# Past forget-gate page gather moved from the decay phase onto the GpSimd queue alongside prompt attention

A Trainium2 kernel in raw Bass, reviewed for correctness before it was run.

## The reference

~~~python
import jax, jax.numpy as jnp
from jax import lax
import numpy as np
D_MODEL = 1024
BATCH = 1
SEQ = 512
DEPTH = 2
DEC_BATCH = 8
DEC_SEQ = 8
PAST_LEN = 2048
PAGE_SIZE = 128
N_A_LAYERS = DEPTH // 2
N_B_LAYERS = DEPTH - N_A_LAYERS
A_EXPAND = 128
A_HEADS = D_MODEL // A_EXPAND
A_DK = A_EXPAND
A_DV = D_MODEL // A_HEADS
A_CHUNK = 64
B_HEADS = 16
B_HEAD_DIM = D_MODEL // B_HEADS
Q_BLOCK = 128
D_FF = ((8 * D_MODEL // 3 + 255) // 256) * 256
RMS_EPS = 1e-6
MASK_VALUE = -1e30
MIN_F = 1e-30
kernel_name = 'hgrn2_fox_yoco_step'
F32 = jnp.float32
def rmsnorm(x, g):
    xf = x.astype(F32)
    y = xf * lax.rsqrt(jnp.mean(xf * xf, axis=-1, keepdims=True) + RMS_EPS)
    return (y * g.astype(F32)).astype(x.dtype)
def swiglu_ffn(x, g, w_gu, w_down):
    h = rmsnorm(x, g) @ w_gu
    a, b = jnp.split(h, 2, axis=-1)
    return (jax.nn.silu(a) * b) @ w_down
def gla_chunked(q, k, logf, v, s0):
    B, L, H, DK = q.shape
    DV = v.shape[-1]
    c = min(A_CHUNK, L)
    n = -(-L // c)
    pad = n * c - L
    if pad:
        pw = ((0, 0), (0, pad), (0, 0), (0, 0))
        q, k, logf, v = (jnp.pad(t, pw) for t in (q, k, logf, v))
    def chunks(t):
        return t.reshape(B, n, c, H, t.shape[-1]).transpose(1, 0, 3, 2, 4)
    causal = jnp.tril(jnp.ones((c, c), dtype=bool))[None, None, :, :, None]
    def step(S, inp):
        qc, kc, gc, vc = inp
        b = jnp.cumsum(gc, axis=2)
        diff = b[:, :, :, None, :] - b[:, :, None, :, :]
        decay = jnp.where(causal, jnp.exp(jnp.where(causal, diff, 0.0)), 0.0)
        att = jnp.sum(qc[:, :, :, None, :] * kc[:, :, None, :, :] * decay, axis=-1)
        o = jnp.einsum('bhts,bhsv->bhtv', att, vc) + jnp.einsum('bhtd,bhdv->bhtv', qc * jnp.exp(b), S)
        b_last = b[:, :, -1]
        S = jnp.exp(b_last)[..., None] * S + jnp.einsum(
            'bhsd,bhsv->bhdv', kc * jnp.exp(b_last[:, :, None, :] - b), vc)
        return S, o
    s_fin, o = lax.scan(step, s0, (chunks(q), chunks(k), chunks(logf), chunks(v)))
    o = o.transpose(1, 0, 3, 2, 4).reshape(B, n * c, H, DV)[:, :L]
    return o, s_fin
def hgrn2_mixer(x, s0, norm_g, w_in, lb, o_g, w_out):
    B, L, _ = x.shape
    kd = A_HEADS * A_DK
    vd = A_HEADS * A_DV
    h = rmsnorm(x, norm_g) @ w_in
    q, fz, inp, gate = jnp.split(h, [kd, 2 * kd, 2 * kd + vd], axis=-1)
    q = q.reshape(B, L, A_HEADS, A_DK).astype(F32)
    fz = fz.reshape(B, L, A_HEADS, A_DK).astype(F32)
    v = inp.reshape(B, L, A_HEADS, A_DV).astype(F32)
    lb = lb.reshape(A_HEADS, A_DK).astype(F32)
    f = lb + (1.0 - lb) * jax.nn.sigmoid(fz)
    logf = jnp.log(jnp.maximum(f, MIN_F))
    k = (1.0 - lb) * jax.nn.sigmoid(-fz)
    o, s_new = gla_chunked(q, k, logf, v, s0.astype(F32))
    o = rmsnorm(o, o_g).reshape(B, L, vd).astype(x.dtype) * jax.nn.silu(gate)
    return o @ w_out, s_new
def shared_kv(x, kv_g, w_kvf, b_f, k_g):
    B, L, _ = x.shape
    hd = B_HEADS * B_HEAD_DIM
    h = rmsnorm(x, kv_g) @ w_kvf
    k, v, fz = jnp.split(h, [hd, 2 * hd], axis=-1)
    k = rmsnorm(k.reshape(B, L, B_HEADS, B_HEAD_DIM), k_g)
    v = v.reshape(B, L, B_HEADS, B_HEAD_DIM)
    logf = jax.nn.log_sigmoid(fz.astype(F32) + b_f.astype(F32))
    return k, v, logf
def fox_attention(q, k, v, cq, ck, q_pos, k_pos):
    B, Lq, H, Dh = q.shape
    blk = min(Q_BLOCK, Lq)
    nb = -(-Lq // blk)
    pad = nb * blk - Lq
    if pad:
        q = jnp.pad(q, ((0, 0), (0, pad), (0, 0), (0, 0)))
        cq = jnp.pad(cq, ((0, 0), (0, pad), (0, 0)), mode='edge')
        q_pos = jnp.pad(q_pos, (0, pad), mode='edge')
    qb = q.reshape(B, nb, blk, H, Dh).transpose(1, 0, 2, 3, 4)
    cb = cq.reshape(B, nb, blk, H).transpose(1, 0, 3, 2)
    pb = q_pos.reshape(nb, blk)
    ckt = ck.transpose(0, 2, 1)
    scale = Dh ** -0.5
    def block(args):
        qi, ci, pi = args
        s = jnp.einsum('bqhd,bkhd->bhqk', qi, k).astype(F32) * scale
        s = s + ci[..., None] - ckt[:, :, None, :]
        s = jnp.where(k_pos[None, :] <= pi[:, None], s, MASK_VALUE)
        p = jax.nn.softmax(s, axis=-1).astype(v.dtype)
        return jnp.einsum('bhqk,bkhd->bqhd', p, v)
    o = lax.map(block, (qb, cb, pb))
    return o.transpose(1, 0, 2, 3, 4).reshape(B, nb * blk, H, Dh)[:, :Lq]
def run_trunk(x, a_states, past_k, past_v, past_logf,
              a_norm, a_w_in, a_lb_eff, a_onorm, a_w_out,
              kv_norm, w_kvf, b_f, k_norm,
              b_norm, b_wq, q_norm, b_wo,
              ffn_norm, w_gate_up, w_down):
    B, L, _ = x.shape
    past_len = 0 if past_k is None else past_k.shape[1]
    new_a = []
    for layer in range(DEPTH):
        if layer < N_A_LAYERS:
            o, s = hgrn2_mixer(x, a_states[layer], a_norm[layer], a_w_in[layer],
                               a_lb_eff[layer], a_onorm[layer], a_w_out[layer])
            new_a.append(s)
            x = x + o
        else:
            j = layer - N_A_LAYERS
            if j == 0:
                k_new, v_new, logf_new = shared_kv(x, kv_norm, w_kvf, b_f, k_norm)
                if past_k is None:
                    k_all, v_all = k_new, v_new
                    c_all = jnp.cumsum(logf_new, axis=1)
                else:
                    k_all = jnp.concatenate([past_k, k_new.astype(past_k.dtype)], axis=1)
                    v_all = jnp.concatenate([past_v, v_new.astype(past_v.dtype)], axis=1)
                    c_all = jnp.cumsum(jnp.concatenate([past_logf.astype(F32), logf_new], axis=1), axis=1)
                cq = c_all[:, past_len:]
                q_pos = past_len + jnp.arange(L, dtype=jnp.int32)
                k_pos = jnp.arange(past_len + L, dtype=jnp.int32)
            h = rmsnorm(x, b_norm[j])
            q = rmsnorm((h @ b_wq[j]).reshape(B, L, B_HEADS, B_HEAD_DIM), q_norm[j])
            o = fox_attention(q, k_all.astype(q.dtype), v_all.astype(q.dtype), cq, c_all, q_pos, k_pos)
            x = x + o.reshape(B, L, B_HEADS * B_HEAD_DIM) @ b_wo[j]
        x = x + swiglu_ffn(x, ffn_norm[layer], w_gate_up[layer], w_down[layer])
    return x, jnp.stack(new_a), k_new, v_new, logf_new
def setup_inputs(seed: int = 0) -> dict:
    key = jax.random.key(seed)
    ks = jax.random.split(key, 24)
    n_pages = PAST_LEN // PAGE_SIZE
    n_used = DEC_BATCH * n_pages
    n_pool = (5 * n_used + 3) // 4
    res = (2 * DEPTH) ** -0.5
    sd = D_MODEL ** -0.5
    def nrm(k, shape, s):
        return s * jax.random.normal(k, shape, F32)
    def gain(k, shape):
        return 1.0 + 0.05 * jax.random.normal(k, shape, F32)
    page_table = jax.random.permutation(ks[6], n_pool)[:n_used].reshape(DEC_BATCH, n_pages).astype(jnp.int32)
    return {
        'x_prompt': nrm(ks[0], (BATCH, SEQ, D_MODEL), 1.0),
        'x_sample': nrm(ks[1], (DEC_BATCH, DEC_SEQ, D_MODEL), 1.0),
        'state_hgrn': nrm(ks[2], (N_A_LAYERS, DEC_BATCH, A_HEADS, A_DK, A_DV), 0.5),
        'cache_k': nrm(ks[3], (n_pool, PAGE_SIZE, B_HEADS, B_HEAD_DIM), 1.0),
        'cache_v': nrm(ks[4], (n_pool, PAGE_SIZE, B_HEADS, B_HEAD_DIM), 1.0),
        'cache_logf': jax.nn.log_sigmoid(3.0 + jax.random.normal(ks[5], (n_pool, PAGE_SIZE, B_HEADS), F32)),
        'page_table': page_table,
        'a_norm': gain(ks[7], (N_A_LAYERS, D_MODEL)),
        'a_w_in': nrm(ks[8], (N_A_LAYERS, D_MODEL, 2 * A_HEADS * A_DK + 2 * A_HEADS * A_DV), sd),
        'a_lb': nrm(ks[9], (N_A_LAYERS, A_HEADS * A_DK), 0.5),
        'a_onorm': gain(ks[10], (N_A_LAYERS, A_DV)),
        'a_w_out': nrm(ks[11], (N_A_LAYERS, A_HEADS * A_DV, D_MODEL), sd * res),
        'kv_norm': gain(ks[12], (D_MODEL,)),
        'w_kvf': nrm(ks[13], (D_MODEL, 2 * B_HEADS * B_HEAD_DIM + B_HEADS), sd),
        'b_f': 3.0 + nrm(ks[14], (B_HEADS,), 0.1),
        'k_norm': gain(ks[15], (B_HEAD_DIM,)),
        'b_norm': gain(ks[16], (N_B_LAYERS, D_MODEL)),
        'b_wq': nrm(ks[17], (N_B_LAYERS, D_MODEL, B_HEADS * B_HEAD_DIM), sd),
        'q_norm': gain(ks[18], (N_B_LAYERS, B_HEAD_DIM)),
        'b_wo': nrm(ks[19], (N_B_LAYERS, B_HEADS * B_HEAD_DIM, D_MODEL), sd * res),
        'ffn_norm': gain(ks[20], (DEPTH, D_MODEL)),
        'w_gate_up': nrm(ks[21], (DEPTH, D_MODEL, 2 * D_FF), sd),
        'w_down': nrm(ks[22], (DEPTH, D_FF, D_MODEL), (D_FF ** -0.5) * res),
    }
def reference(x_prompt, x_sample, state_hgrn, cache_k, cache_v, cache_logf, page_table,
              a_norm, a_w_in, a_lb, a_onorm, a_w_out,
              kv_norm, w_kvf, b_f, k_norm,
              b_norm, b_wq, q_norm, b_wo,
              ffn_norm, w_gate_up, w_down):
    p = jax.nn.softmax(a_lb.astype(F32), axis=0)
    lb_eff = jnp.cumsum(p, axis=0) - p[:1]
    weights = (a_norm, a_w_in, lb_eff, a_onorm, a_w_out, kv_norm, w_kvf, b_f, k_norm,
               b_norm, b_wq, q_norm, b_wo, ffn_norm, w_gate_up, w_down)
    s0_prompt = jnp.zeros((N_A_LAYERS, x_prompt.shape[0], A_HEADS, A_DK, A_DV), F32)
    y_prompt, hgrn_prompt, k_prompt, v_prompt, logf_prompt = run_trunk(
        x_prompt, s0_prompt, None, None, None, *weights)
    db, n_pages = page_table.shape
    past_len = n_pages * cache_k.shape[1]
    past_k = cache_k[page_table].reshape(db, past_len, B_HEADS, B_HEAD_DIM)
    past_v = cache_v[page_table].reshape(db, past_len, B_HEADS, B_HEAD_DIM)
    past_logf = cache_logf[page_table].reshape(db, past_len, B_HEADS)
    y_sample, hgrn_sample, k_sample, v_sample, logf_sample = run_trunk(
        x_sample, state_hgrn, past_k, past_v, past_logf, *weights)
    return (y_prompt, y_sample, hgrn_prompt, k_prompt, v_prompt, logf_prompt,
            hgrn_sample, k_sample, v_sample, logf_sample)
_drawn_inputs = setup_inputs
def setup_inputs(seed=0):
    import zlib
    import numpy as np
    out = dict(_drawn_inputs(seed))
    spreads = {}
    factors = {'cache_logf': 2.934, 'a_onorm': 3.198, 'b_norm': 8.0, 'q_norm': 8.0}
    for name, (base, spread) in spreads.items():
        noise = np.random.default_rng([zlib.crc32(name.encode()), seed]).standard_normal(out[name].shape)
        drawn = base * np.exp(spread * noise) if base else spread * noise
        out[name] = __import__('jax').numpy.asarray(drawn.astype(out[name].dtype))
    for name, factor in factors.items():
        out[name] = (out[name] * factor).astype(out[name].dtype)
    return out
~~~

## The kernel before

This version passed the check below.

Parts that the change does not touch are left out, as marked.

~~~python
from contextlib import ExitStack
import numpy as np
import concourse.bass as bass
from concourse import mybir
F32 = mybir.dt.float32
F32R = mybir.dt.float32r
I32 = mybir.dt.int32
ACT = mybir.ActivationFunctionType
ALU = mybir.AluOpType
AX = mybir.AxisListType
P = 128
D = 1024
KD = D // P
SEQ = 512
NB, NQ = 8, 8
NS = NB * NQ
T = SEQ + NS
HALF = T // 2
H = 8
BH, DH = 16, 64
FF = 2816
KF = FF // P
PAGES, PAGE = 16, 128
PAST = PAGES * PAGE
EPS = 1e-6
MIN_F = 1e-30
MASK = -1e30
LEVELS = 7
SLEVELS = 3
LN_LIFT = 50
# ... lines 31 to 69 left out
class Core:
    def __init__(self, nc, stack):
        self.nc, self.stack, self.open = nc, stack, []
    def sb(self, stack, name, shape, dt=F32):
        return stack.enter_context(self.nc.sbuf_tensor(name, shape, dt))
    def sem(self, name):
        self.open.append(self.nc.alloc_semaphore(name=name))
# ... lines 77 to 83 left out
def load_inputs(k):
    nc, x = k.nc, k.xT
    with ExitStack() as st:
# ... lines 87 to 89 left out
        with nc.Block() as block:
            @block.sync
            def _(sp):
                sp.dma_start(rows[:, 0:4, :], k.x_prompt.rearrange("b (c p) d -> p (b c) d", p=P)).then_inc(xrows, 16)
                sp.dma_start(rows[0:NS, 4, :], k.x_sample.rearrange("b q d -> (b q) d")).then_inc(xrows, 16)
                for dst, src in k.const_loads:
                    sp.dma_start(dst, src, allow_slow_non_contiguous=True).then_inc(loaded, 16)
                sp.wait_ge(loaded, 16 * n_const)
            @block.tensor
            def _(pe):
                pe.wait_ge(loaded, 16 * n_const)
                pe.wait_ge(xrows, 32)
                for f in range(KD):
                    if f >= 2:
                        pe.wait_ge(stored, f - 1)
                    for c in range(4):
                        nc.tensor.transpose(k.ps[:, 2 * (f % 2), c * P:(c + 1) * P], rows[:, c, f * P:(f + 1) * P], k.ident[:])
# ... lines 107 to 109 left out
            def _(dve):
                for f in range(KD):
                    dve.wait_ge(turned, f + 1)
                    nc.vector.tensor_copy(x[:, f, 0:SEQ], k.ps[:, 2 * (f % 2), :])
                    nc.vector.tensor_copy(x[:, f, SEQ:T], k.ps[:, 2 * (f % 2) + 1, 0:NS]).then_inc(stored, 1)
def norm(k, name, gain):
    nc, x = k.nc, k.xT
    with ExitStack() as st:
# ... lines 118 to 122 left out
        with nc.Block() as block:
            @block.scalar
            def _(act):
                for f in range(KD):
                    if f >= 2:
                        act.wait_ge(summed, f - 1)
                    nc.scalar.activation(sq[:, f % 2, :], x[:, f, :], ACT.Square).then_inc(squared, 1)
                act.wait_ge(summed, KD)
                nc.scalar.activation(halves(rstd[:]), k.ps[:, 0:2, 0:HALF], ACT.Ln, scale=1.0 / KD,
                                     bias=k.eps[:, 0:1]).then_inc(logged, 1)
# ... lines 133 to 138 left out
            def _(pe):
                for f in range(KD):
                    pe.wait_ge(squared, f + 1)
                    for a in range(2):
                        mm = nc.tensor.matmul(k.ps[:, a, 0:HALF], k.mean[:], sq[:, f % 2, a * HALF:(a + 1) * HALF],
                                              start=f == 0, stop=f == KD - 1)
                    mm.then_inc(summed, 1)
            @block.vector
            def _(dve):
# ... lines 148 to 156 left out
def dense(k, name, weight, kt, chunks, ah, al, pairs, col_of, evacuate, swiglu=None):
# ... lines 158 to 164 left out
    with ExitStack() as st:
# ... lines 166 to 169 left out
        with nc.Block() as block:
            @block.sync
            def _(sp):
                sp.sem_inc(low, 2)
                with sp.Fori(0, pairs) as i:
                    for v in range(units):
                        u, c = divmod(v, chunks)
                        sp.wait_ge(low, i * units + v + 1)
                        sp.dma_start(wraw[:, v % 2, :, :], w[:, c * kt:(c + 1) * kt, bass.ds(col_of(i, u), P)]
                                     ).then_inc(loaded[v % 2], 16)
            @block.scalar
            def _(act):
# ... lines 182 to 184 left out
                with act.Fori(0, pairs) as i:
                    for v in range(units):
                        act.wait_ge(loaded[v % 2], (i * (units // 2) + v // 2) * 16 + 16)
                        act.wait_ge(used, i * units + v + 1)
                        act.activation(wh[:, v % 2, :, :], wraw[:, v % 2, :, :], ACT.Copy).then_inc(high, 1)
# ... lines 190 to 193 left out
            @block.gpsimd
            def _(pool):
                with pool.Fori(0, pairs) as i:
                    for v in range(units):
                        pool.wait_ge(high, i * units + v + 1)
                        pool.tensor_tensor(wl[:, v % 2, :, :], wraw[:, v % 2, :, :],
                                           wh[:, v % 2, :, :].bitcast(F32), ALU.subtract).then_inc(low, 1)
# ... lines 201 to 242 left out
def hgrn(k):
# ... lines 244 to 250 left out
    C = 5
    W = 2 * C
    N = H * C
    with ExitStack() as st:
# ... lines 255 to 267 left out
        S = sb("S", [P, 2, P])
# ... lines 269 to 310 left out
        with nc.Block() as block:
            @block.sync
            def _(sp):
# ... lines 314 to 318 left out
                def put(i, s):
# ... lines 320 to 324 left out
                    sp.dma_start(k.out["hgrn_sample"][0].rearrange("b h d v -> h d b v")[bass.ds(head, 1)]
                                 .rearrange("h d b v -> (h d) b v"), snew[:]).then_inc(e["stored"], 16)
                    sp.wait_ge(e["pstored"], head * 16 + 16)
                    sp.wait_ge(e["stored"], head * 16 + 16)
                    sp.sem_inc(e["free"], 1)
                sp.sem_inc(e["free"], 2)
# ... lines 331 to 339 left out
            def _(pe):
# ... lines 341 to 348 left out
                def sums(a):
# ... lines 350 to 356 left out
                    for bank, c0, c1 in cuts + [(0, w, w + 2 * n)]:
                        for n_, part in enumerate((lth, ltl)):
                            mm = pe.matmul(ps[:, bank, 0:c1 - c0], part[0:n, :], decay[0:n, c0:c1],
                                           start=n_ == 0, stop=n_ == 1)
                    mm.then_inc(e["summed"], 1)
                def score(a):
                    x, n = a.ex(), a.n
# ... lines 364 to 374 left out
                    pe.matmul(ps[0:n, 3 + at // 512, at % 512:at % 512 + n], kk[:, a.hs, a.cols], a.z(0),
                              start=True, stop=True).then_inc(e["scored"], 1)
                def advance(a):
                    n, vv, qq = a.n, vt[:, a.c, :], qd[:, a.s, :]
                    pe.wait_ge(e["attended"], a.done)
                    pe.wait_ge(e["keyrows"], a.done)
                    if not a.sample:
                        pe.matmul(ps[:, 7, 0:P], vv, att[:], start=True, stop=a.c == 0)
                        if a.c > 0:
                            pe.matmul(ps[:, 7, 0:P], S[:, a.hs], qq, start=False, stop=True)
                        pe.matmul(ps[:, 7, P:2 * P], kt[:], vv, start=True, stop=True).then_inc(e["read"], 1)
                        return
                    pe.matmul(ps[:, 7, 0:NS], vv[0:NS], att[0:NS, 0:NS], start=True, stop=True)
# ... lines 388 to 409 left out
            def _(act):
# ... lines 411 to 414 left out
                def logs(head, s):
                    act.wait_ge(e["lifted"], head + 1)
                    act.activation(lf[:, s, 0:T], f[:], ACT.Ln).then_inc(e["logged"], 1)
                def turn(a):
                    act.wait_ge(e["turned"], a.done)
                    act.activation(lth[0:a.n, :], ps[0:a.n, 6, 0:P], ACT.Copy).then_inc(e["high"], 1)
                    act.activation(vt[0:a.n, a.c, :], ps[0:a.n, 6, P:2 * P], ACT.Copy).then_inc(e["valued"], 1)
                def sums(a):
                    n = a.n
                    act.wait_ge(e["summed"], a.done)
                    act.activation(a.ex(), ps[:, 1:3, :].rearrange("p a n -> p (a n)")[:, 0:a.levels * n]
                                   .rearrange("p (l n) -> p l n", n=n), ACT.Exp)
# ... lines 427 to 462 left out
            @block.gpsimd
            def _(pool):
                def sums(a):
                    x, keys = a.ex(), kk[:, a.hs, a.cols]
                    if a.c == 0:
                        pool.wait_ge(e["scaled"], a.head + 1)
                    pool.wait_ge(e["decayed"], a.done)
                    for l in range(a.levels):
                        b = 1 << l
                        xv, kv = (r.rearrange("p (a r b) -> p a r b", r=2, b=b)[:, :, 0, :] for r in (x[:, l, :], keys))
                        pool.tensor_tensor(xv, xv, kv, ALU.mult)
                    dk = kd[:, a.s, 0:a.n]
                    pool.tensor_tensor(dk, dk, keys, ALU.mult).then_inc(e["keys"], 1)
                    if a.sample:
                        pool.wait_ge(e["valued"], a.done)
                        pool.wait_ge(e["free"], a.head + 2)
                        pool.tensor_tensor(vm[:], vt[0:NS, a.c, :].unsqueeze(1).broadcast_to([NS, NB, P]),
                                           k.batch[:].rearrange("p (b v) -> p b v", b=NB), ALU.mult).then_inc(e["vmasked"], 1)
                steps(pool, {"turn": none, "sum": sums, "score": none, "advance": none}, none, ("sum", "advance"))
            @block.vector
            def _(dve):
# ... lines 484 to 494 left out
                def logs(head, s):
                    dve.wait_ge(e["logged"], head + 1)
                    dve.scalar_tensor_tensor(lf[:, s, 0:T], tiny[:], -LN_LIFT * float(np.log(2.0)) / (2.0 ** LN_LIFT - 1.0),
                                             lf[:, s, 0:T], ALU.mult, ALU.add).then_inc(e["logf"], 1)
                def turn(a):
                    dve.wait_ge(e["high"], a.done)
# ... lines 501 to 564 left out
                dve.sem_inc(e["olow"], 1)
                dve.memset(lf[:, 0, T:T + NS], 0.0).then_inc(e["zero"], 1)
                dve.memset(lf[:, 1, T:T + NS], 0.0).then_inc(e["zero"], 1)
                dve.memset(v[:, :, T:T + NS], 0.0).then_inc(e["zero"], 1)
                dve.memset(kd[:], 0.0).then_inc(e["zero"], 1)
# ... lines 570 to 596 left out
def forget_values(k, xh, xl):
# ... lines 598 to 600 left out
    with ExitStack() as tmp:
# ... lines 602 to 608 left out
        with nc.Block() as block:
            @block.sync
            def _(sp):
                sp.dma_start(w[:], k.w["w_kvf"].rearrange("(k p) n -> p k n", p=P)[:, :, 2 * D:2 * D + BH]).then_inc(e["loaded"], 16)
                sp.dma_start(bf[:], k.w["b_f"].rearrange("(p o) -> p o", o=1), allow_slow_non_contiguous=True).then_inc(e["loaded"], 16)
                sp.dma_start(tri[:], k.w["c_tri"]).then_inc(e["loaded"], 16)
                sp.wait_ge(e["rows"], 1)
                sp.dma_start(k.out["logf_prompt"].rearrange("b (c p) h -> p (b c) h", p=P), lfrows[:, 0:4, :]).then_inc(e["stored"], 16)
                sp.dma_start(k.out["logf_sample"].rearrange("b q h -> (b q) h"), lfrows[0:NS, 4, :]).then_inc(e["stored"], 16)
                sp.wait_ge(e["c"], 2)
                sp.dma_start(k.cum_prompt.rearrange("s h n -> h s n"), c2[:]).then_inc(e["cstored"], 16)
                sp.wait_ge(e["stored"], 32)
                sp.wait_ge(e["cstored"], 16)
            @block.scalar
            def _(act):
                act.wait_ge(e["loaded"], 48)
                act.activation(wh[:], w[:], ACT.Copy).then_inc(e["high"], 1)
                act.wait_ge(e["summed"], 1)
                act.activation(halves(z[:]), ps[0:BH, 0:2, 0:HALF], ACT.Identity, bias=bf[:, 0:1]).then_inc(e["z"], 1)
                act.wait_ge(e["z"], 1)
# ... lines 629 to 637 left out
            def _(dve):
# ... lines 639 to 641 left out
                dve.wait_ge(e["ln"], 1)
                dve.scalar_tensor_tensor(lf[:], z[:], 0.0, ab[:], ALU.min, ALU.subtract).then_inc(e["logf"], 1)
                dve.wait_ge(e["turned"], 1)
                dve.tensor_copy(lfrows[:, 0:4, :], ps[:, 2, 0:4 * BH].rearrange("p (c h) -> p c h", c=4))
                dve.tensor_copy(lfrows[0:NS, 4, :], ps[0:NS, 2, 4 * BH:5 * BH]).then_inc(e["rows"], 1)
            @block.tensor
            def _(pe):
                pe.wait_ge(e["low"], 1)
                for t in range(KD):
                    for n, (wt, at) in enumerate(((wh, xh), (wh, xl), (wl, xh))):
                        for a in range(2):
                            mm = pe.matmul(ps[0:BH, a, 0:HALF], wt[:, t, :], at[:, t, a * HALF:(a + 1) * HALF],
                                           start=t == 0 and n == 0, stop=t == KD - 1 and n == 2)
                mm.then_inc(e["summed"], 1)
                pe.wait_ge(e["logf"], 1)
                for c in range(5):
# ... lines 658 to 661 left out
                for c in range(4):
                    for i in range(c + 1):
                        mm = pe.matmul(ps[0:BH, 3, c * P:(c + 1) * P], lfrows[:, i, :], (tri if i == c else ones)[:],
                                       start=i == 0, stop=i == c)
                mm.then_inc(e["cum"], 1)
def head_rows(k, name, flat, first, gain=None, rows=None):
    nc, ps = k.nc, k.ps
    e = {n: k.sem(name + "_" + n) for n in ("squared", "summed", "logged", "rstd", "y", "kept", "turned", "rows")}
    with ExitStack() as tmp:
        sq, rstd, y = (k.sb(tmp, name + n, [P, T]) for n in ("_sq", "_rstd", "_y"))
        tile = lambda j: flat[:, bass.ds((j + first) * T, T)]
        with nc.Block() as block:
            @block.scalar
            def _(act):
                with act.Fori(0, KD) as j:
                    if gain is not None:
                        act.activation(sq[:], tile(j), ACT.Square).then_inc(e["squared"], 1)
                        act.wait_ge(e["summed"], j + 1)
                        act.activation(halves(rstd[:]), ps[:, 0:2, 0:HALF], ACT.Ln, bias=k.eps[:, 0:1]).then_inc(e["logged"], 1)
                        act.wait_ge(e["logged"], j + 1)
# ... lines 682 to 688 left out
            def _(dve):
                if rows is not None:
                    dve.sem_inc(e["rows"], 1)
                if gain is not None:
                    dve.sem_inc(e["kept"], 1)
                with dve.Fori(0, KD) as j:
                    if rows is not None:
                        dve.wait_ge(e["rows"], j + 1)
                    if gain is not None:
                        dve.wait_ge(e["kept"], j + 1)
                        dve.wait_ge(e["rstd"], j + 1)
                        dve.scalar_tensor_tensor(y[:], tile(j), gain, rstd[:], ALU.mult, ALU.mult).then_inc(e["y"], 1)
                    else:
                        dve.tensor_copy(y[:], tile(j)).then_inc(e["y"], 1)
            @block.gpsimd
            def _(pool):
                if gain is not None:
                    with pool.Fori(0, KD) as j:
                        pool.wait_ge(e["y"], j + 1)
                        pool.tensor_copy(tile(j), y[:]).then_inc(e["kept"], 1)
            @block.tensor
            def _(pe):
                with pe.Fori(0, KD) as j:
                    if gain is not None:
                        pe.wait_ge(e["squared"], j + 1)
                        for a in range(2):
                            mm = pe.matmul(ps[:, a, 0:HALF], k.headmean[:], sq[:, a * HALF:(a + 1) * HALF], start=True, stop=True)
                        mm.then_inc(e["summed"], 1)
                    if rows is not None:
                        pe.wait_ge(e["y"], j + 1)
                        pe.wait_ge(e["rows"], j + 1)
                        for c in range(4):
                            pe.transpose(ps[:, 4, c * P:(c + 1) * P], y[:, c * P:(c + 1) * P], k.ident[:])
                        pe.transpose(ps[0:NS, 5, 0:P], y[:, SEQ:T], k.ident[:]).then_inc(e["turned"], 1)
def prompt_attention(k, kf, qf, vrows, oT):
    nc, ps = k.nc, k.ps
    e = {n: k.sem("pa_" + n) for n in ("const", "staged", "scored", "max", "exp", "inv", "scaled", "turned", "rows", "mixed", "done")}
    U = 8
    with ExitStack() as st:
        kj, qj, vj = k.sb(st, "pa_k", [P, SEQ]), k.sb(st, "pa_q", [P, SEQ]), k.sb(st, "pa_v", [P, 4, P])
        bl, br = k.sb(st, "pa_bl", [2, 2, SEQ]), k.sb(st, "pa_br", [2, 2, SEQ])
        causal = k.sb(st, "pa_causal", [P, P])
        nm, tot, inv = (k.sb(st, n, [P, 2]) for n in ("pa_nm", "pa_tot", "pa_inv"))
        pr, pt = k.sb(st, "pa_pr", [P, 2, SEQ]), k.sb(st, "pa_pt", [P, 2, SEQ])
        with nc.Block() as block:
            @block.sync
            def _(sp):
                sp.dma_start(causal[:], k.w["c_causal"]).then_inc(e["const"], 16)
                for a in range(2):
                    sp.dma_start(bl[0:1, a, :], k.w["c_ones"][0:1, 0:SEQ]).then_inc(e["const"], 16)
                    sp.dma_start(br[1:2, a, :], k.w["c_ones"][0:1, 0:SEQ]).then_inc(e["const"], 16)
                sp.sem_inc(e["done"], 1)
                with sp.Fori(0, KD) as j:
                    sp.wait_ge(e["done"], j + 1)
                    sp.dma_start(kj[:], kf[:, bass.ds(j * T, SEQ)]).then_inc(e["staged"], 16)
                    sp.dma_start(qj[:], qf[:, bass.ds(j * T, SEQ)]).then_inc(e["staged"], 16)
                    sp.dma_start(vj[:], vrows[:, 0:4, bass.ds(j * P, P)]).then_inc(e["staged"], 16)
                    sp.dma_start(bl[1:2, :, :], k.cum_prompt[0][bass.ds(2 * j, 2)].unsqueeze(0)).then_inc(e["staged"], 16)
                    sp.dma_start(br[0:1, :, :], k.cum_prompt[1][bass.ds(2 * j, 2)].unsqueeze(0)).then_inc(e["staged"], 16)
            @block.tensor
            def _(pe):
                def score(j, u):
                    a, i = divmod(u, 4)
                    n = (i + 1) * P
                    if u >= 2:
                        pe.wait_ge(e["exp"], U * j + u - 1)
                    r = slice(DH * a, DH * (a + 1))
                    out = ps[:, u % 2, 0:n]
                    pe.matmul(out, qj[r, i * P:(i + 1) * P], kj[r, 0:n], start=True, stop=False)
                    pe.matmul(ps[:, u % 2, i * P:n], k.ident[:], causal[:], start=False, stop=False)
                    pe.matmul(out, bl[:, a, i * P:(i + 1) * P], br[:, a, 0:n], start=False, stop=True
                              ).then_inc(e["scored"], 1)
                def turn(j, u):
                    pe.wait_ge(e["scaled"], U * j + u + 1)
                    if u >= 2:
                        pe.wait_ge(e["rows"], U * j + u - 1)
                    for c in range(u % 4 + 1):
                        mm = pe.transpose(ps[:, 2 + u % 2, c * P:(c + 1) * P], pr[:, u % 2, c * P:(c + 1) * P], k.ident[:])
                    mm.then_inc(e["turned"], 1)
# ... lines 768 to 774 left out
                pe.wait_ge(e["const"], 80)
                with pe.Fori(0, KD) as j:
                    pe.wait_ge(e["staged"], 80 * j + 80)
                    pe.wait_ge(e["done"], j + 1)
# ... lines 779 to 786 left out
            def _(act):
                with act.Fori(0, KD) as j:
                    for u in range(U):
                        n = (u % 4 + 1) * P
                        act.wait_ge(e["max"], U * j + u + 1)
                        if u >= 2:
                            act.wait_ge(e["turned"], U * j + u - 1)
                        act.activation(pr[:, u % 2, 0:n], ps[:, u % 2, 0:n], ACT.Exp, bias=nm[:, u % 2:u % 2 + 1],
                                       accum_out=tot[:, u % 2:u % 2 + 1]).then_inc(e["exp"], 1)
            @block.vector
            def _(dve):
                def rows(j, u):
                    n = (u % 4 + 1) * P
                    dve.wait_ge(e["turned"], U * j + u + 1)
                    if u >= 2:
                        dve.wait_ge(e["mixed"], U * j + u - 1)
                    dve.tensor_copy(pt[:, u % 2, 0:n], ps[:, 2 + u % 2, 0:n]).then_inc(e["rows"], 1)
                with dve.Fori(0, KD) as j:
                    for u in range(U):
                        n = (u % 4 + 1) * P
                        s = slice(u % 2, u % 2 + 1)
                        dve.wait_ge(e["scored"], U * j + u + 1)
                        if u >= 2:
                            dve.wait_ge(e["exp"], U * j + u - 1)
                        dve.tensor_reduce(nm[:, s], ps[:, u % 2, 0:n], AX.X, ALU.max, negate=True).then_inc(e["max"], 1)
                        if u >= 1:
                            rows(j, u - 1)
                        dve.wait_ge(e["exp"], U * j + u + 1)
                        dve.reciprocal(inv[:, s], tot[:, s]).then_inc(e["inv"], 1)
                        dve.wait_ge(e["inv"], U * j + u + 1)
                        dve.tensor_scalar(pr[:, u % 2, 0:n], pr[:, u % 2, 0:n], inv[:, s], None, ALU.mult).then_inc(e["scaled"], 1)
                    rows(j, U - 1)
                    dve.wait_ge(e["mixed"], U * j + U)
                    dve.tensor_copy(oT[:, bass.ds(j * T, SEQ)], ps[:, 4, :]).then_inc(e["done"], 1)
def past_decay(k):
    nc, ps = k.nc, k.ps
    e = {n: k.sem("pd_" + n) for n in ("pages", "gathered", "summed", "off", "neg", "new", "stored")}
    with ExitStack() as st:
        pages = k.sb(st, "pd_pages", [1, NB * PAGES], I32)
        lf = k.sb(st, "pd_lf", [P, PAGES, NB * BH])
        lnew = k.sb(st, "pd_new", [P, NQ])
        tri = k.sb(st, "pd_tri", [P, P])
        off = k.sb(st, "pd_off", [P, PAGES + 1])
        cnew = k.sb(st, "pd_cnew", [P, NQ])
        neg = k.sb(st, "pd_neg", [P, PAST + NQ])
        with nc.Block() as block:
            @block.sync
            def _(sp):
                sp.dma_start(pages[:], k.w["page_table"].rearrange("b p -> (b p)").unsqueeze(0)).then_inc(e["pages"], 16)
                sp.dma_start(tri[:], k.w["c_tri"]).then_inc(e["gathered"], 16)
                for b in range(NB):
                    sp.dma_start(lnew[b * BH:(b + 1) * BH, :], k.out["logf_sample"][b].rearrange("q h -> h q"),
                                 allow_slow_non_contiguous=True).then_inc(e["gathered"], 16)
                sp.wait_ge(e["pages"], 16)
                with sp.Fori(0, NB) as b:
                    for p in range(PAGES):
                        page = sp.value_load(pages[0:1, bass.ds(b * PAGES + p, 1)], min_val=0, max_val=k.n_pool - 1)
                        sp.dma_start(lf[:, p, bass.ds(b * BH, BH)], k.w["cache_logf"][bass.ds(page, 1)]
                                     .rearrange("o t h -> t (o h)")).then_inc(e["gathered"], 16)
                sp.wait_ge(e["neg"], PAGES + 1)
                sp.wait_ge(e["new"], NQ)
                sp.dma_start(k.neg_decay, neg[:]).then_inc(e["stored"], 16)
                sp.dma_start(k.new_decay.rearrange("b (h q) -> (b h) q", h=BH), cnew[:]).then_inc(e["stored"], 16)
                sp.wait_ge(e["stored"], 32)
            @block.tensor
            def _(pe):
                pe.wait_ge(e["gathered"], 16 * (1 + NB + NB * PAGES))
                for p in range(PAGES):
                    mm = pe.matmul(ps[:, p // 4, (p % 4) * P:(p % 4 + 1) * P], lf[:, p, :], tri[:], start=True, stop=True)
                mm.then_inc(e["summed"], 1)
            @block.vector
            def _(dve):
                dve.memset(off[:, 0:1], 0.0).then_inc(e["off"], 1)
                dve.wait_ge(e["summed"], 1)
                for p in range(PAGES):
                    local = ps[:, p // 4, (p % 4) * P:(p % 4 + 1) * P]
                    dve.wait_ge(e["off"], p + 1)
                    dve.tensor_tensor(off[:, p + 1:p + 2], off[:, p:p + 1], local[:, P - 1:P], ALU.add).then_inc(e["off"], 1)
                    dve.tensor_scalar(neg[:, p * P:(p + 1) * P], local, off[:, p:p + 1], -1.0, ALU.add, ALU.mult).then_inc(e["neg"], 1)
                for q in range(NQ):
                    before = off[:, PAGES:PAGES + 1] if q == 0 else cnew[:, q - 1:q]
                    dve.wait_ge(e["off"], PAGES + 1)
                    if q > 0:
                        dve.wait_ge(e["new"], q)
                    dve.tensor_tensor(cnew[:, q:q + 1], before, lnew[:, q:q + 1], ALU.add).then_inc(e["new"], 1)
                dve.wait_ge(e["new"], NQ)
                dve.tensor_scalar(neg[:, PAST:PAST + NQ], cnew[:], -1.0, None, ALU.mult).then_inc(e["neg"], 1)
def sample_attention(k, ks, qs, oT):
    nc, ps = k.nc, k.ps
    e = {n: k.sem("sa_" + n) for n in (
        "const", "zero", "rows", "vnew", "pages", "q", "qh", "ql", "turned", "kh", "kl", "used", "scored", "mx", "max", "exp",
        "sum", "inv", "pturned", "ph", "pl", "tailt", "tail", "vh", "vl", "pv", "om", "picked", "done")}
    kload = [k.sem(f"sa_kload{s}") for s in range(2)]
    vload = [k.sem(f"sa_vload{s}") for s in range(2)]
    G, J = 4, KD
    STEPS, HV = G * J, 2 * PAGES
    INSIDE = HV - 6
    KSLOTS, VSLOTS = 3, 4
    with ExitStack() as st:
        sb = lambda n, shape, dt=F32: k.sb(st, "sa_" + n, shape, dt)
        pages = sb("pages", [1, NB * PAGES], I32)
        kp, vp = sb("kp", [P, 2, 4, D]), sb("vp", [P, 2, 4, D])
        kh, kl = sb("kh", [P, KSLOTS, SEQ], F32R), sb("kl", [P, KSLOTS, SEQ], F32R)
# ... lines 890 to 896 left out
        pr, ptail, ptt = sb("pr", [P, PAST]), sb("ptail", [P, NQ]), sb("ptt", [NQ, P])
        ph, pl = sb("ph", [P, PAGES, P], F32R), sb("pl", [P, PAGES, P], F32R)
        om = sb("om", [P, D])
        cache = {"k": k.w["cache_k"].rearrange("n t h d -> n t (h d)"), "v": k.w["cache_v"].rearrange("n t h d -> n t (h d)")}
# ... lines 901 to 906 left out
        LEAD = 3
        with nc.Block() as block:
            @block.sync
            def _(sp):
                sp.dma_start(pages[:], k.w["page_table"].rearrange("b p -> (b p)").unsqueeze(0)).then_inc(e["pages"], 16)
                for dst, src in ((rowl[0:BH, :], "c_headrow"), (scausal[:], "c_scausal"), (pickq[:], "c_pickq"),
                                 (rowhead[:], "c_rowhead")):
                    sp.dma_start(dst, k.w[src]).then_inc(e["const"], 16)
                sp.dma_start(rowr[BH:BH + 1, :], k.w["c_ones"]).then_inc(e["const"], 16)
                sp.wait_ge(e["pages"], 16)
                sp.sem_inc(e["turned"], 2 * J)
                sp.sem_inc(e["vl"], 16)
# ... lines 919 to 1087 left out
            def _(dve):
# ... lines 1089 to 1117 left out
                def body(b, c):
# ... lines 1119 to 1132 left out
                    dve.wait_ge(e["mx"], (G + 1) * b + G + 1)
                    dve.tensor_reduce(nm[:], mx[:], AX.X, ALU.max, negate=True).then_inc(e["max"], 1)
                    for h in late[1:]:
                        value_low(c, h)
# ... lines 1137 to 1151 left out
                    if c is not None:
                        finish(c)
                dve.memset(qz[:], 0.0).then_inc(e["zero"], 1)
                dve.wait_ge(e["zero"], 1)
                queries(0)
                query_low(0)
                body(0, None)
                with dve.Fori(0, NB - 1) as c:
                    body(c + 1, c)
                for h in range(HV):
                    value_low(NB - 1, h)
                outputs(NB - 1)
                finish(NB - 1)
def blocks(ap, count, step, first, n):
    pattern = [list(ap.ap[0]), [P + step, count], [1, n]]
    return bass.AP(ap.tensor, ap.offset + first, pattern)
def split_rows(k, oT):
    high, low = k.sem("sr_high"), k.sem("sr_low")
    flat = [t[:].rearrange("p k n -> p (k n)") for t in (k.xh, k.xl)]
    with k.nc.Block() as block:
        @block.scalar
        def _(act):
            act.activation(flat[0], oT[:], ACT.Copy).then_inc(high, 1)
        @block.vector
        def _(dve):
            dve.wait_ge(high, 1)
            dve.tensor_tensor(flat[1], oT[:], flat[0].bitcast(F32), ALU.subtract).then_inc(low, 1)
def with_split(k, name):
    st = ExitStack()
    k.xh, k.xl = k.sb(st, name + "_xh", [P, KD, T], F32R), k.sb(st, name + "_xl", [P, KD, T], F32R)
    return st
def fox(k, gains):
    nc = k.nc
    with ExitStack() as so:
        oT = k.sb(so, "oT", [P, KD * T])
        ks = k.sb(so, "k_new", [P, KD, NS])
        qs = k.sb(so, "q_new", [P, KD, NS + NQ])
        with ExitStack() as st:
            kv, q = k.sb(st, "kv", [P, 2 * KD * T]), k.sb(st, "qf", [P, KD * T])
            with with_split(k, "kvx"):
                norm(k, "kvn", gains["kv_norm"])
                dense(k, "kvf", k.w["w_kvf"], KD, 1, k.xh, k.xl, KD, lambda i, u: (i * 2 + u) * P, store_to(kv[:]))
                forget_values(k, k.xh, k.xl)
                norm(k, "bn", gains["b_norm"])
                dense(k, "wq", k.w["b_wq"][0], KD, 1, k.xh, k.xl, KD // 2, lambda i, u: (i * 2 + u) * P, store_to(q[:]))
            vrows = k.sb(st, "v_rows", [P, 5, D])
            head_rows(k, "vr", kv, KD, rows=vrows)
            store_rows(k, "v", vrows)
            with ExitStack() as kr:
                krows = k.sb(kr, "k_rows", [P, 5, D])
                head_rows(k, "kr", kv, 0, gain=k.kn[:, 0:1], rows=krows)
                store_rows(k, "k", krows)
            k.retire()
            head_rows(k, "qr", q, 0, gain=k.qn8[:, 0:1])
            prompt_attention(k, kv, q, vrows, oT)
            copied = k.sem("new_copied")
            with nc.Block() as block:
                @block.vector
                def _(dve):
                    dve.tensor_copy(ks[:], kv[:, 0:KD * T].rearrange("p (j n) -> p j n", j=KD)[:, :, SEQ:T]).then_inc(copied, 1)
                    dve.memset(qs[:, :, NS:NS + NQ], 0.0).then_inc(copied, 1)
                    dve.tensor_copy(qs[:, :, 0:NS], q[:].rearrange("p (j n) -> p j n", j=KD)[:, :, SEQ:T]).then_inc(copied, 1)
        past_decay(k)
        sample_attention(k, ks, qs, oT)
        k.retire()
        with with_split(k, "ox"):
            split_rows(k, oT)
            dense(k, "wo", k.w["b_wo"][0], KD, 1, k.xh, k.xl, KD // 2, lambda i, u: (i * 2 + u) * P, add_to_stream(k))
def store_rows(k, which, rows):
    done = k.sem(which + "_stored")
    with k.nc.Block() as block:
        @block.sync
        def _(sp):
            sp.dma_start(k.out[which + "_prompt"].rearrange("b (c p) h d -> p (b c) (h d)", p=P), rows[:, 0:4, :]).then_inc(done, 16)
            sp.dma_start(k.out[which + "_sample"].rearrange("b q h d -> (b q) (h d)"), rows[0:NS, 4, :]).then_inc(done, 16)
            sp.wait_ge(done, 32)
def store_y(k):
    nc = k.nc
    turned, copied, stored = (k.sem("y_" + n) for n in ("turned", "copied", "stored"))
    with ExitStack() as st:
        rows = k.sb(st, "y_rows", [P, 5, D])
        with nc.Block() as block:
            @block.tensor
            def _(pe):
                for f in range(KD):
                    b = 2 * (f % 2)
                    if f >= 2:
                        pe.wait_ge(copied, f - 1)
                    for c in range(4):
                        pe.transpose(k.ps[:, b, c * P:(c + 1) * P], k.xT[:, f, c * P:(c + 1) * P], k.ident[:])
                    pe.transpose(k.ps[0:NS, b + 1, 0:P], k.xT[:, f, SEQ:T], k.ident[:]).then_inc(turned, 1)
            @block.vector
            def _(dve):
                for f in range(KD):
                    b = 2 * (f % 2)
                    dve.wait_ge(turned, f + 1)
# ... lines 1248 to 1250 left out
            def _(sp):
                sp.wait_ge(copied, KD)
                sp.dma_start(k.out["y_prompt"].rearrange("b (c p) d -> p (b c) d", p=P), rows[:, 0:4, :]).then_inc(stored, 16)
                sp.dma_start(k.out["y_sample"].rearrange("b q d -> (b q) d"), rows[0:NS, 4, :]).then_inc(stored, 16)
                sp.wait_ge(stored, 32)
OUTS = [("y_prompt", (1, SEQ, D)), ("y_sample", (NB, NQ, D)), ("hgrn_prompt", (1, 1, H, P, P)),
        ("k_prompt", (1, SEQ, BH, DH)), ("v_prompt", (1, SEQ, BH, DH)), ("logf_prompt", (1, SEQ, BH)),
        ("hgrn_sample", (1, NB, H, P, P)), ("k_sample", (NB, NQ, BH, DH)), ("v_sample", (NB, NQ, BH, DH)),
        ("logf_sample", (NB, NQ, BH))]
def ffn(k, name, layer, gain):
    with ExitStack() as st:
        st.enter_context(with_split(k, name))
        norm(k, name + "n", gain)
# ... lines 1264 to 1278 left out
def program(nc, a, outs, stop_after=99):
    with ExitStack() as stack:
# ... lines 1281 to 1284 left out
        k.ps = stack.enter_context(nc.psum_tensor("ps", [P, 8, 512], F32))
# ... lines 1286 to 1291 left out
        k.cum_prompt = nc.dram_tensor("cum_prompt", [2, BH, SEQ], F32).ap()
        k.neg_decay = nc.dram_tensor("neg_decay", [NB * BH, PAST + NQ], F32).ap()
        k.new_decay = nc.dram_tensor("new_decay", [NB, BH * NQ], F32).ap()
# ... lines 1295 to 1358 left out
_INS = ["x_prompt", "x_sample", "state_hgrn", "cache_k", "cache_v", "cache_logf", "page_table", "a_norm", "a_w_in", "a_lb",
        "a_onorm", "a_w_out", "kv_norm", "w_kvf", "b_f", "k_norm", "b_norm", "b_wq", "q_norm", "b_wo", "ffn_norm",
        "w_gate_up", "w_down"]
def kernel(**inputs):
# ... lines 1363 to 1368 left out
    aps = {n: nc.dram_tensor("in_" + n, v.shape, mybir.dt.from_np(v.dtype), kind="ExternalInput").ap()
           for n, v in arrays.items()}
    outs = {n: nc.dram_tensor("out_" + n, s, F32, kind="ExternalOutput").ap() for n, s in OUTS}
# ... lines 1372 to 1375 left out
~~~

## The change

The sample path needs 128 pages of `cache_logf` in SBUF before it can form the cumulative decay of the past. Gathering them inside `past_decay` left every compute engine waiting on small DMAs. This version issues the page-table load and the 128 page copies from the GpSimd queue during `prompt_attention`, where that queue has no other work. `past_decay` then receives the filled tile and two semaphores, and its matmuls wait on the gather's completion count.

~~~diff
--- before.py
+++ after.py
@@ -719,9 +719,9 @@
                         pe.wait_ge(e["rows"], j + 1)
                         for c in range(4):
                             pe.transpose(ps[:, 4, c * P:(c + 1) * P], y[:, c * P:(c + 1) * P], k.ident[:])
                         pe.transpose(ps[0:NS, 5, 0:P], y[:, SEQ:T], k.ident[:]).then_inc(e["turned"], 1)
-def prompt_attention(k, kf, qf, vrows, oT):
+def prompt_attention(k, kf, qf, vrows, oT, pages, past_logf, past_sems):
     nc, ps = k.nc, k.ps
     e = {n: k.sem("pa_" + n) for n in ("const", "staged", "scored", "max", "exp", "inv", "scaled", "turned", "rows", "mixed", "done")}
     U = 8
     with ExitStack() as st:
@@ -730,8 +730,17 @@
         causal = k.sb(st, "pa_causal", [P, P])
         nm, tot, inv = (k.sb(st, n, [P, 2]) for n in ("pa_nm", "pa_tot", "pa_inv"))
         pr, pt = k.sb(st, "pa_pr", [P, 2, SEQ]), k.sb(st, "pa_pt", [P, 2, SEQ])
         with nc.Block() as block:
+            @block.gpsimd
+            def _(pool):
+                pool.dma_start(pages[:], k.w["page_table"].rearrange("b p -> (b p)").unsqueeze(0)).then_inc(past_sems["pages"], 16)
+                pool.wait_ge(past_sems["pages"], 16)
+                with pool.Fori(0, NB) as b:
+                    for p in range(PAGES):
+                        page = pool.value_load(pages[0:1, bass.ds(b * PAGES + p, 1)], min_val=0, max_val=k.n_pool - 1)
+                        pool.dma_start(past_logf[:, p, bass.ds(b * BH, BH)], k.w["cache_logf"][bass.ds(page, 1)]
+                                       .rearrange("o t h -> t (o h)")).then_inc(past_sems["gathered"], 16)
             @block.sync
             def _(sp):
                 sp.dma_start(causal[:], k.w["c_causal"]).then_inc(e["const"], 16)
                 for a in range(2):
@@ -817,41 +826,33 @@
                         dve.tensor_scalar(pr[:, u % 2, 0:n], pr[:, u % 2, 0:n], inv[:, s], None, ALU.mult).then_inc(e["scaled"], 1)
                     rows(j, U - 1)
                     dve.wait_ge(e["mixed"], U * j + U)
                     dve.tensor_copy(oT[:, bass.ds(j * T, SEQ)], ps[:, 4, :]).then_inc(e["done"], 1)
-def past_decay(k):
+def past_decay(k, lf, past_sems):
     nc, ps = k.nc, k.ps
-    e = {n: k.sem("pd_" + n) for n in ("pages", "gathered", "summed", "off", "neg", "new", "stored")}
+    e = {n: k.sem("pd_" + n) for n in ("loaded", "summed", "off", "neg", "new", "stored")}
     with ExitStack() as st:
-        pages = k.sb(st, "pd_pages", [1, NB * PAGES], I32)
-        lf = k.sb(st, "pd_lf", [P, PAGES, NB * BH])
         lnew = k.sb(st, "pd_new", [P, NQ])
         tri = k.sb(st, "pd_tri", [P, P])
         off = k.sb(st, "pd_off", [P, PAGES + 1])
         cnew = k.sb(st, "pd_cnew", [P, NQ])
         neg = k.sb(st, "pd_neg", [P, PAST + NQ])
         with nc.Block() as block:
             @block.sync
             def _(sp):
-                sp.dma_start(pages[:], k.w["page_table"].rearrange("b p -> (b p)").unsqueeze(0)).then_inc(e["pages"], 16)
-                sp.dma_start(tri[:], k.w["c_tri"]).then_inc(e["gathered"], 16)
+                sp.dma_start(tri[:], k.w["c_tri"]).then_inc(e["loaded"], 16)
                 for b in range(NB):
                     sp.dma_start(lnew[b * BH:(b + 1) * BH, :], k.out["logf_sample"][b].rearrange("q h -> h q"),
-                                 allow_slow_non_contiguous=True).then_inc(e["gathered"], 16)
-                sp.wait_ge(e["pages"], 16)
-                with sp.Fori(0, NB) as b:
-                    for p in range(PAGES):
-                        page = sp.value_load(pages[0:1, bass.ds(b * PAGES + p, 1)], min_val=0, max_val=k.n_pool - 1)
-                        sp.dma_start(lf[:, p, bass.ds(b * BH, BH)], k.w["cache_logf"][bass.ds(page, 1)]
-                                     .rearrange("o t h -> t (o h)")).then_inc(e["gathered"], 16)
+                                 allow_slow_non_contiguous=True).then_inc(e["loaded"], 16)
                 sp.wait_ge(e["neg"], PAGES + 1)
                 sp.wait_ge(e["new"], NQ)
                 sp.dma_start(k.neg_decay, neg[:]).then_inc(e["stored"], 16)
                 sp.dma_start(k.new_decay.rearrange("b (h q) -> (b h) q", h=BH), cnew[:]).then_inc(e["stored"], 16)
                 sp.wait_ge(e["stored"], 32)
             @block.tensor
             def _(pe):
-                pe.wait_ge(e["gathered"], 16 * (1 + NB + NB * PAGES))
+                pe.wait_ge(e["loaded"], 16 * (1 + NB))
+                pe.wait_ge(past_sems["gathered"], 16 * NB * PAGES)
                 for p in range(PAGES):
                     mm = pe.matmul(ps[:, p // 4, (p % 4) * P:(p % 4 + 1) * P], lf[:, p, :], tri[:], start=True, stop=True)
                 mm.then_inc(e["summed"], 1)
             @block.vector
@@ -1181,12 +1182,14 @@
     k.xh, k.xl = k.sb(st, name + "_xh", [P, KD, T], F32R), k.sb(st, name + "_xl", [P, KD, T], F32R)
     return st
 def fox(k, gains):
     nc = k.nc
-    with ExitStack() as so:
+    with ExitStack() as so, ExitStack() as so_past:
         oT = k.sb(so, "oT", [P, KD * T])
         ks = k.sb(so, "k_new", [P, KD, NS])
         qs = k.sb(so, "q_new", [P, KD, NS + NQ])
+        pages = k.sb(so_past, "past_pages", [1, NB * PAGES], I32)
+        past_logf = k.sb(so_past, "past_logf", [P, PAGES, NB * BH])
         with ExitStack() as st:
             kv, q = k.sb(st, "kv", [P, 2 * KD * T]), k.sb(st, "qf", [P, KD * T])
             with with_split(k, "kvx"):
                 norm(k, "kvn", gains["kv_norm"])
@@ -1202,17 +1205,19 @@
                 head_rows(k, "kr", kv, 0, gain=k.kn[:, 0:1], rows=krows)
                 store_rows(k, "k", krows)
             k.retire()
             head_rows(k, "qr", q, 0, gain=k.qn8[:, 0:1])
-            prompt_attention(k, kv, q, vrows, oT)
+            past_sems = {n: k.sem("past_" + n) for n in ("pages", "gathered")}
+            prompt_attention(k, kv, q, vrows, oT, pages, past_logf, past_sems)
             copied = k.sem("new_copied")
             with nc.Block() as block:
                 @block.vector
                 def _(dve):
                     dve.tensor_copy(ks[:], kv[:, 0:KD * T].rearrange("p (j n) -> p j n", j=KD)[:, :, SEQ:T]).then_inc(copied, 1)
                     dve.memset(qs[:, :, NS:NS + NQ], 0.0).then_inc(copied, 1)
                     dve.tensor_copy(qs[:, :, 0:NS], q[:].rearrange("p (j n) -> p j n", j=KD)[:, :, SEQ:T]).then_inc(copied, 1)
-        past_decay(k)
+        past_decay(k, past_logf, past_sems)
+        so_past.close()
         sample_attention(k, ks, qs, oT)
         k.retire()
         with with_split(k, "ox"):
             split_rows(k, oT)
~~~

## The check

The check is the build for the chip, then a run in the instruction-level simulator with its race detector on. The run must end, and the outputs must be finite and agree with the reference within bounds. The ways it can end:

A. it passes
B. a data race: two accesses to the same memory (SBUF, PSUM or DRAM) that nothing orders, a PSUM bank conflict among them
C. a semaphore race: a wait that different increments can meet, or an increment or clear that is not ordered with a wait and can change what the wait sees
D. deadlock or hang: instructions wait on each other for ever, whether the build finds the cycle, the simulator stops, or the run times out
E. NaN or inf turns up in an output or on the way
F. wrong values: finite, but they differ from the reference by more than the check allows
G. a read of memory that was never written or still holds another tile's data, or an access out of bounds
H. the build refuses the kernel: no space, an operand or instruction that the hardware rules do not allow, or a check of the builder such as low-precision accumulation
I. the chip stops the program with an error

## The review, before the run

**Gather data, `past_logf`.** The writers are 128 DMAs from `pool.Fori(0, NB)` with 16 pages per trip. Each one fills `past_logf[:, p, bass.ds(b * BH, BH)]`. The slices are disjoint over `p` and `b`, and 8 × 16 columns × 16 pages cover the whole tile, so nothing unwritten is read.

The only reader is the matmul on `lf[:, p, :]`, behind `pe.wait_ge(past_sems["gathered"], 16 * NB * PAGES)`. That waits for 2048, and the increments sum to 128 × 16 = 2048. Only the full total satisfies the wait, so unordered completion among the DMAs cannot release it early. The Pool body of the attention block has no wait on `past_sems["gathered"]`. Both the tile and the semaphore outlive that block, so this is safe.

**Page table, `pages`.** One DMA adds 16 and `pool.wait_ge(past_sems["pages"], 16)` precedes every `pool.value_load`. The loads run on the same engine that issues the dependent copies. The index `b * PAGES + p` reaches 127 of 128, and the bounds 0 to `k.n_pool - 1` are as before.

**Start of the Pool body.** It begins with a DMA and no wait, so it relies on the block boundary. The previous version already relied on that for an absent engine: `head_rows` has no sync body, yet `prompt_attention`'s sync body starts writing `pa_causal` at once. `pages` and `past_logf` are also reserved from the top of `fox`, so no phase of `fox` uses those bytes before the gather.

**Semaphore lifetime.** `past_sems` is created after the `k.retire()` that follows the key rows. The next `k.retire()` comes after `sample_attention`, so neither semaphore is cleared between producer and consumer. The net cost is one more open semaphore (7 became 6 + 2). From the names listed, about 61 are open in this stretch, against 256 in hardware.

**Split semaphore in `past_decay`.** `loaded` receives one `tri` load and eight `lnew` loads, and PE waits for `16 * (1 + NB)`. DVE reads `lnew` only after `summed`, which PE raises after that wait. No use of the removed `pages` or `gathered` keys remains.

**Buffer reuse.** `so_past.close()` runs after `past_decay`, whose matmuls have consumed the whole gather, and Pool's reads of `pages` end with the attention block. `sample_attention` may then overwrite the bytes as it did before. Allocation stays last-in first-out: `oT`, `ks`, `qs`, then the two past tiles, then `st`. The second exit of the empty stack does nothing.

**Space.** The added tiles cost 8192 + 512 bytes per partition. The tightest point is `dense` under `kvx`:
- `xT` 18,432, `oT` 18,432, `ks` and `qs` 4,352, past tiles 8,704, `kv` and `q` 55,296, split pair 36,864.
- Weight buffers are about 24,576, and hidden constants are perhaps 10 KB.

That is about 177 KB. The Trainium skill's SBUF page gives roughly 208 KiB usable on trn2, so it fits. The later `v_rows` and `k_rows` stage is smaller.

**Names.** Semaphore `past_pages` and tensor `past_pages` share a string. The passing version already had `pa_inv` and `pd_pages` in both roles.

**PSUM and numerics.** Pool touches no PSUM, and the matmul operands and their order are unchanged. No dtype cast occurs in the copies.

**Progress.** The only `wait_ge` in Pool's body is on its own page load, and no attention engine's body waits on Pool, so those waits form no cycle. Each copy moves 128 short rows. The Trainium skill's DMA page says descriptor generation on GpSimd can be starved by VectorE's two-port modes; that costs time and does not affect correctness.

**Least trusted place.** It is the move of register-addressed DMA and `value_load` from the sync engine to GpSimd. The visible code shows no earlier GpSimd use of either. The GpSimd path handles plain copies and irregular addressing, and the body is otherwise identical to the one sync ran, so a refusal is unlikely.

Chances: A 87%, B 3%, C 1%, D 2%, E 0.5%, F 1%, G 1%, H 4%, I 0.5%.

Forecast: A.

## The result

The version passed the check.

## Why

**The copies may outlive the block that issues them.** The Pool body has no wait on `past_sems["gathered"]`. Three things make that harmless.

- The tile is allocated with `past_logf = k.sb(so_past, "past_logf", ...)`, outside `st`, so closing `st` does not release it.
- The semaphores are made after one `k.retire()`, and the next comes only after `sample_attention`.
- The sole reader stands behind `pe.wait_ge(past_sems["gathered"], 16 * NB * PAGES)`.

Eight trips of 16 copies, each adding 16, give 2048, which is the value waited for. Only the full total passes, so the order of completion does not matter. Allocating the tile first in `st` would have let the `pd_` tiles take the same bytes. That slip was not run.

**The index.** `pool.wait_ge(past_sems["pages"], 16)` stands before the loop, and the page-table load is the only increment of that semaphore. `value_load` therefore reads `pages` after the table has landed, at indices 0 to 127. Without that line it could read those bytes before the table had landed. That was not run either.

**The slices.** `past_logf[:, p, bass.ds(b * BH, BH)]` covers 16 columns for each `b` and `p`. The 128 slices are disjoint and fill the tile, so the matmuls on `lf[:, p, :]` read nothing unwritten.

**The split counts.** `loaded` receives one `tri` load and eight `lnew` loads, which is 144, and PE waits for `16 * (1 + NB)`. DVE reads `lnew` and the sums behind `summed`, which PE raises after both waits.

**Release.** `so_past.close()` follows `past_decay`. Its SP body waits for `neg` and for the stores, and `neg` depends on the matmuls that consumed the tile. Moving the close above `past_decay` would have freed the tile before the matmuls had read it.

**Space.** The two tiles add 8,704 bytes per partition. The items that can be counted at the `kvx` stage come to 166,656 bytes, below the limit of about 208 KiB given in the Trainium skill's SBUF page. The build accepted the layout.

**What the evidence does not settle.** The bodies of `Core.retire` and the kernel-wide allocations are among the lines left out. The lifetime argument rests on where the calls stand and on this version's pass; in the lines shown, the earlier version carries no semaphore from one phase to the next. The pass shows that the build and simulator accept `value_load` and register-addressed copies on Pool here. No timing is shown, so whether the overlap saves time is open.

## On a chip

The 128 copies now use descriptors generated by software on GpSimd. The Trainium skill's hang-debugging page lists too many descriptors for the Pool queue's SBUF carveout as a cause of hangs, and its SBUF page says VectorE's two-port modes can starve descriptor generation. Nothing shown tells whether 128 copies of 128 rows of 64 bytes, issued beside attention, meet either limit on a chip.

## The review in hindsight

The forecast was right. The deciding step was the lifetime check: "Both the tile and the semaphore outlive that block, so this is safe." It was joined to an exact count, 128 × 16 = 2048 against the wait.

The start of the Pool body was also closed with evidence from the passing version. There, `head_rows` shows no sync body, yet the sync body of `prompt_attention` starts writing at once.

The review named the move of `value_load` and register-addressed copies to Pool as the least trusted place and gave a build refusal 4%. The visible code could not close that point, and the run did.

One gap remains. On the Pool queue it weighed starvation by VectorE but not the capacity for descriptors. That did not affect this check.

## What to carry to other kernels

When a load is moved into an earlier phase, check that its tile and its semaphore both live from the first issue to the last reader, and that the tile is released only after the reader has finished. Where the loads of a loop are issued with no wait between them, count the increments over all loop trips and wait for the full total, because a partial count does not then tell which bytes have landed. When one shared semaphore is split in two, recount both sums and make sure every consumer still stands behind the one it needs. When DMAs move to the GpSimd queue, check the limits of software descriptor generation separately.
